# A change to a kernel

A Trainium2 kernel in raw Bass. Each change is traced through the code before it is run; then its result is given, and at the end why.

## The inputs

From the reference program:

~~~python
D_MODEL = 1024
BATCH = 1
SEQ = 512
DEPTH = 2
N_EVEN = (DEPTH + 1) // 2
N_ODD = DEPTH // 2
NORM_EPS = 1e-6
D_FF = 4 * D_MODEL
LRU_WIDTH = D_MODEL // 2
LRU_BLOCKS = 8
LRU_BLOCK = LRU_WIDTH // LRU_BLOCKS
CONV_WIDTH = 4
LRU_C = 8.0
RWKV_WIDTH = D_MODEL // 2
RWKV_HEAD = 64
RWKV_HEADS = RWKV_WIDTH // RWKV_HEAD
DECAY_LORA = 64
AAA_LORA = 64
GATE_LORA = 128
RWKV_LN_EPS = 64e-5
RWKV_COLS = 3 * RWKV_WIDTH + DECAY_LORA + AAA_LORA + GATE_LORA
AB_IN = 2 * LRU_WIDTH + RWKV_COLS
RET_HEADS = 4
RET_QK = D_MODEL
RET_V = 2 * D_MODEL
RET_DK = RET_QK // RET_HEADS
RET_DV = RET_V // RET_HEADS
RET_CHUNK = 128
RET_EPS = 1e-6
ROPE_BASE = 10000.0
RET_IN = 2 * RET_QK + 2 * RET_V
kernel_name = "hybrid_rglru_rwkv7_retention_trunk"
~~~

The reference program's inputs, by name, type and shape:

~~~text
x: float32 [1, 512, 1024]
norm_mix_pre: float32 [2, 1024]
norm_mix_post: float32 [2, 1024]
norm_ffn_pre: float32 [2, 1024]
norm_ffn_post: float32 [2, 1024]
ffn_w_in: float32 [2, 1024, 4096]
ffn_w_out: float32 [2, 4096, 1024]
ab_w_in: float32 [1, 1024, 2816]
ab_w_out: float32 [1, 1024, 1024]
lru_conv_w: float32 [1, 4, 512]
lru_conv_b: float32 [1, 512]
lru_wa: float32 [1, 8, 64, 64]
lru_ba: float32 [1, 512]
lru_wx: float32 [1, 8, 64, 64]
lru_bx: float32 [1, 512]
lru_lambda: float32 [1, 512]
rwkv_mu: float32 [1, 1792]
rwkv_w0: float32 [1, 512]
rwkv_w2: float32 [1, 64, 512]
rwkv_a0: float32 [1, 512]
rwkv_a2: float32 [1, 64, 512]
rwkv_g2: float32 [1, 128, 512]
rwkv_k_k: float32 [1, 512]
rwkv_k_a: float32 [1, 512]
rwkv_r_k: float32 [1, 512]
rwkv_ln_w: float32 [1, 512]
rwkv_ln_b: float32 [1, 512]
ret_w_in: float32 [1, 1024, 6144]
ret_w_out: float32 [1, 2048, 1024]
~~~

## The kernel

This version passes the check below. Parts that the changes do not touch are left out, as marked.

~~~python
from contextlib import ExitStack
import numpy as np
import concourse.bass as bass
from concourse import mybir
F32 = mybir.dt.float32
F32R = mybir.dt.float32r
ALU = mybir.AluOpType
ACT = mybir.ActivationFunctionType
P = 128
D = 1024
T = 512
KT = D // P
TT = T // P
FF = 4 * D
EPS = 1e-6
C = 64
# ... lines 17 to 22 stand in the diff
RET_DV = 512
CHUNK = 2048
RING = 3
QUARTERS = 4
def in_chunk(pair):
    return 4 * pair if pair else 1
def out_chunk(pair):
    return 7 + 4 * pair if pair + 1 < PAIRS else 16
AG_CHUNKS = [in_chunk(pair) + 2 for pair in range(PAIRS)]
FFN0_CHUNK = 17
SEVEN = 3
RET_CHUNK0 = FFN0_CHUNK + 11 * SEVEN + 8
# ... lines 35 to 40 left out
HALF = T // 2
V_NORM = 0
# ... lines 43 to 46 left out
NVEC = V_ONE + 1
# ... lines 48 to 105 left out
class Count:
    def __init__(self):
        self.n = [0] * 8
    def next(self, b):
        self.n[b] += 1
        return self.n[b]
    def now(self, b):
        return self.n[b]
def trunk_kernel(nc, x, weights, pairs, vectors, const, ret_const, last_gain, out):
    with ExitStack() as ctx:
        def sb(name, cols, dt=F32):
            return ctx.enter_context(nc.sbuf_tensor(name, [P] + (cols if isinstance(cols, list) else [cols]), dt))
        sems = {}
        def S(name):
            name = SERIES_OF.get(name, (name,))[0]
            if name not in sems:
                sems[name] = ctx.enter_context(nc.semaphore(name))
            return sems[name]
# ... lines 124 to 131 left out
        fT = nc.alloc_sbuf_tensor_at("fT", [P, TT, D], F32, offset=f_at)
        XH = sb("XH", [KT, T], F32R)
        XL = sb("XL", [KT, T], F32R)
        ring = (nc.sbuf_base + 31) // 32 * 32
        sb("ring", RING * 2 * CHUNK + 8)
        raw, WL, WH = [], [], []
        for i in range(RING):
            at = ring + i * 8 * CHUNK
            raw.append(nc.alloc_sbuf_tensor_at(f"raw{i}", [P, CHUNK], F32, offset=at))
            WL.append(nc.alloc_sbuf_tensor_at(f"WL{i}", [P, CHUNK], F32R, offset=at))
            WH.append(nc.alloc_sbuf_tensor_at(f"WH{i}", [P, CHUNK], F32R, offset=at + 4 * CHUNK))
        cst = sb("cst", NCONST)
        vec = sb("vec", NVEC)
# ... lines 145 to 151 stand in the diff
        start = nc.sbuf_base + (ring - nc.sbuf_base) % 2048
        sb("arena", (start - nc.sbuf_base + ARENA) // 4 + 8)
        class Place:
# ... lines 155 to 182 left out
        AH, AL = ffn("AH", [KT, T], F32R), ffn("AL", [KT, T], F32R)
        relu, squared = ffn("relu", [2, T]), ffn("squared", [2, T])
# ... lines 185 to 187 left out
        first_squared = nc.alloc_sbuf_tensor_at("first_squared", [P, 4, T], F32, offset=start + 4 * KT * T)
# ... lines 189 to 209 left out
        SC_AT, NSC = [0, 512, 896, 1152], 1280
# ... lines 211 to 216 left out
        bank = [twin[i // 2][:, i % 2 * T:(i % 2 + 1) * T] for i in range(8)]
        eye = cst[:, K_EYE:K_EYE + P]
# ... lines 219 to 223 left out
        X = [(XH[:, kt, :], XL[:, kt, :]) for kt in range(KT)]
# ... lines 225 to 257 left out
        def first_half_lo(dve, c):
            dve.wait_ge(S("half_hi"), c + 1)
            nc.vector.tensor_tensor(WL[c][:, :CHUNK // 2], raw[c][:, :CHUNK // 2], WH[c][:, :CHUNK // 2],
                                    ALU.subtract).then_inc(S("half_lo"), 1)
        def second_half_lo(dve, c):
            dve.wait_ge(S("w_hi"), c + 1)
            nc.vector.tensor_tensor(WL[c][:, CHUNK // 2:], raw[c][:, CHUNK // 2:], WH[c][:, CHUNK // 2:],
                                    ALU.subtract).then_inc(S("w_lo"), 1)
        def split_hi(act, c):
            if c < ALL_CHUNKS:
                i, n = c % RING, size(c)
                act.wait_ge(S(f"raw_loaded{i}"), c // RING * 16 + 16)
                nc.scalar.activation(WH[i][:, :n], raw[i][:, :n], ACT.Copy).then_inc(S("w_hi"), 1)
        def split_lo(dve, c):
            if c < ALL_CHUNKS:
                i, n = c % RING, size(c)
                dve.wait_ge(S("w_hi"), c + 1)
                nc.vector.tensor_tensor(WL[i][:, :n], raw[i][:, :n], WH[i][:, :n], ALU.subtract).then_inc(S("w_lo"), 1)
# ... lines 276 to 280 left out
        def split_halves_lo(dve, c, n):
# ... lines 282 to 285 left out
            nc.vector.tensor_tensor(WL[i][:, m:], raw[i][:, m:], WH[i][:, m:], ALU.subtract).then_inc(S("w_lo"), 1)
# ... lines 287 to 293 left out
        def units(pe, use, banks, ws, xs, left=0, tile_ready=None, part=None):
            for b in banks if part is None or part[0] == 0 else ():
                n = use.next(b)
                if n > 1:
                    pe.wait_ge(S(f"acc_free{b}"), n - 1)
            for k, (xh, xl) in enumerate(xs):
                if part is not None and not part[0] <= k < part[1]:
                    continue
                if tile_ready:
                    tile_ready(k)
                for b, w in zip(banks, ws):
                    wh, wl = w[k]
                    first = k == (part[0] if part else 0) and b == banks[0]
                    mm = pe.matmul(bank[b][:], wh, xh, start=(k == 0), stop=False)
                    if first and left > 0:
                        mm.then_inc(S("chunk_left"), 1)
                    mm = pe.matmul(bank[b][:], wh, xl, start=False, stop=False)
                    if first and left > 1:
                        mm.then_inc(S("chunk_left"), 1)
                    mm = pe.matmul(bank[b][:], wl, xh, start=False, stop=(k == len(xs) - 1))
                    if k == len(xs) - 1:
                        mm.then_inc(S(f"acc_full{b}"), 1)
        def token_sums(pe, b, src, first, last):
            for t in range(TT):
                mm = pe.matmul(bank[b][:, t:t + 1], src[:, t * P:(t + 1) * P], ones1, start=(first and t == 0),
                               stop=(last and t == TT - 1), skip_group_check=True)
            return mm
        def spread(pe, b, src):
            for t in range(TT):
                mm = pe.transpose(bank[b][:, t * P:(t + 1) * P], src[:, t:t + 1].to_broadcast([P, P]), eye)
            return mm
        def pre_sums_pe(pe, m):
            if m == 0:
                pe.wait_ge(S("hsq_first"), 1)
                token_sums(pe, 4, sum_a, True, True).then_inc(S("pre_sums"), 1)
                return
            pe.wait_ge(S("hsq_sum_a"), 3 * m + 3)
            token_sums(pe, 4, sum_a, True, False)
# ... lines 332 to 342 stand in the diff
            token_sums(pe, 4, sq[:, KT - 1, :], False, True).then_inc(S("post_sums"), 1)
            pe.wait_ge(S("post_rstd"), m + 1)
            spread(pe, 5, post_rstd).then_inc(S("post_spread"), 1)
        def first_tile(pe, use, m, banks, ws):
            for b in banks:
                n = use.next(b)
                if n > 1:
                    pe.wait_ge(S(f"acc_free{b}"), n - 1)
            xh, xl = X[0]
            pe.wait_ge(S("x_hi"), m * KT + 1)
            for b, w in zip(banks, ws):
# ... lines 354 to 359 left out
            for b, w in zip(banks, ws):
# ... lines 361 to 365 left out
            return tile_ready
        def square_f(act, m, kt, use, b):
            act.wait_ge(S(f"acc_free{b}"), use.next(b))
# ... lines 369 to 376 stand in the diff
            for kt in kts:
                if kt % 2 == 0:
                    act.wait_ge(S(f"x_loaded{kt // 2}"), 16)
                nc.scalar.activation(XH[:, kt, :], h[:, kt, :], ACT.Copy, scale=gain(0, 0, kt)).then_inc(S("x_hi"), 1)
# ... lines 381 to 387 stand in the diff
                                     scale=gain(layer, kind, kt)).then_inc(S("x_hi"), 1)
                nc.scalar.activation(sq[:, kt, :], h[:, kt, :], ACT.Square).then_inc(S("hsq"), 1)
        def pre_root_act(act, m):
            act.wait_ge(S("pre_sums"), m + 1)
# ... lines 392 to 400 stand in the diff
        def pre_sums_dve(dve, m):
            for i in range(3):
                dve.wait_ge(S("hsq"), m * KT + 2 * i + 3)
# ... lines 404 to 414 left out
        def pre_rstd_dve(dve, m):
            dve.wait_ge(S("pre_root"), m + 1)
            nc.vector.reciprocal(pre_rstd, pre_root).then_inc(S("pre_rstd"), 1)
# ... lines 418 to 433 left out
        def residual_dve(dve, m, post, pre=None):
            dve.wait_ge(S("post_root"), m + 1)
            nc.vector.reciprocal(post_rstd, post_root).then_inc(S("post_rstd"), 1)
# ... lines 437 to 452 left out
        def add_to_f(dve, use, b, m, first):
            n = use.next(b)
            dve.wait_ge(S(f"acc_full{b}"), n)
            if first:
                nc.vector.tensor_copy(f[:, m, :], bank[b][:]).then_inc(S(f"acc_free{b}"), 1)
            else:
                nc.vector.tensor_tensor(f[:, m, :], f[:, m, :], bank[b][:], ALU.add).then_inc(S(f"acc_free{b}"), 1)
# ... lines 460 to 465 left out
        def turn_h_act(act, t):
            act.wait_ge(S("h_turned"), t + 1)
            for n in range(2):
                to = hT[t][:, 4 * n:4 * n + 4, :]
                nc.scalar.activation(to, bank[4 + 2 * (t % 2) + n].rearrange("p (k c) -> p k c", c=P), ACT.Copy).then_inc(S("h_by_token"), 1)
        def out_by_token_pe(pe, use, c, done):
            for n, banks in enumerate(TOKEN_BANKS):
                for b in banks:
                    u = use.next(b)
                    if u > 1:
                        pe.wait_ge(S(f"acc_free{b}"), u - 1)
                for half in range(2):
                    cj = c + 4 + 2 * n + half
                    chunk_ready(pe, cj)
                    for t, b in enumerate(banks):
                        tok = slice(t * P, (t + 1) * P)
                        for k in range(4):
                            kt = 4 * half + k
                            if n == 0 and t == 0:
                                pe.wait_ge(S("a_lo"), done + kt + 1)
# ... lines 486 to 491 left out
                        if half == 1:
                            mm.then_inc(S(f"acc_full{b}"), 1)
        def out_by_token_act(act, use, c, q):
            for n, banks in enumerate(TOKEN_BANKS):
                split_hi(act, c + 6 + 2 * n)
                for t, b in enumerate(banks):
                    u = use.next(b)
                    if q == QUARTERS - 1:
                        act.wait_ge(S(f"acc_free{b}"), u)
                        if n * TT + t >= 2:
                            act.wait_ge(S("token_squares"), n * TT + t - 1)
                        nc.scalar.activation(hn[:, t % 2, :], fT[:, t, n * T:(n + 1) * T], ACT.Square,
# ... lines 504 to 511 stand in the diff
            def part(x, t, n):
                return x[:, t, n * T:(n + 1) * T]
            def stored(t):
                dve.wait_ge(S("token_rstd"), t + 1)
                for n in range(2):
                    dve.wait_ge(S("token_term"), n * TT + t + 1)
                    u, at = part(uT, t, n).rearrange("p (k c) -> p k c", c=P), hT[t][:, 4 * n:4 * n + 4, :]
                    nc.vector.scalar_tensor_tensor(at, u, post_rstd[:, t:t + 1], at, ALU.mult, ALU.add).then_inc(S("out_ready"), 1)
            for n, banks in enumerate(TOKEN_BANKS):
                split_lo(dve, c + 6 + 2 * n)
                for t, b in enumerate(banks):
                    u = use.next(b)
                    dve.wait_ge(S(f"acc_full{b}"), u)
                    if q == 0:
                        nc.vector.tensor_copy(part(fT, t, n), bank[b][:]).then_inc(S(f"acc_free{b}"), 1)
                    else:
                        nc.vector.tensor_tensor(part(fT, t, n), part(fT, t, n), bank[b][:],
                                                ALU.add).then_inc(S(f"acc_free{b}"), 1)
                    if q == QUARTERS - 1:
                        dve.wait_ge(S("gain_loaded"), 16)
                        dve.wait_ge(S(f"acc_free{b}"), u)
                        nc.vector.tensor_tensor(part(uT, t, n), part(fT, t, n), gain_row[:, n * T:(n + 1) * T],
                                                ALU.mult).then_inc(S("token_term"), 1)
                        if n:
                            dve.wait_ge(S("token_squares"), TT + t + 1)
                            nc.vector.tensor_tensor(squares[:, 2, t:t + 1], squares[:, 0, t:t + 1], squares[:, 1, t:t + 1],
                                                    ALU.add).then_inc(S("token_sum"), 1)
                            if t == 0:
                                dve.wait_ge(S("h_by_token"), 2 * TT)
                            else:
                                stored(t - 1)
                            dve.wait_ge(S("token_root"), t + 1)
                            nc.vector.reciprocal(post_rstd[:, t:t + 1],
                                                 post_root[:, t:t + 1]).then_inc(S("token_rstd"), 1)
# ... lines 546 to 559 left out
        def seven_pe(pe, use, c, q, done):
            for i, banks in enumerate(SEVEN_BANKS):
                ci = c + 4 + i
                chunk_ready(pe, ci)
                for t, b in enumerate(banks):
                    u = use.next(b)
                    if u > 1:
                        pe.wait_ge(S(f"acc_free{b}"), u - 1)
# ... lines 568 to 576 left out
                    mm.then_inc(S(f"acc_full{b}"), 1)
        def block_ready(pe, i, k, g, done):
            if i < 2:
                pe.wait_ge(S("a_lo"), done + 4 * i + k + 1)
            if i == 3:
                pe.wait_ge(S("sums_lo"), 4 * g + k + 1)
        def seven_by_feature_pe(pe, use, c, q, done):
            for i, banks in enumerate(SEVEN_BANKS):
                ci = c + 4 + i
                chunk_ready(pe, ci)
                for n, b in enumerate(banks):
                    u = use.next(b)
                    if u > 1:
                        pe.wait_ge(S(f"acc_free{b}"), u - 1)
                    for o in range(2):
                        to, j = bank[b][:, o * HALF:(o + 1) * HALF], 2 * n + o
# ... lines 593 to 601 left out
                    mm.then_inc(S(f"acc_full{b}"), 1)
        def seven_act(act, use, c, g):
            for i, banks in enumerate(SEVEN_BANKS):
# ... lines 605 to 609 left out
                if i == 0:
                    sums_high(act, g, 2)
        def sums_high(act, g, k):
            act.wait_ge(S("s_step"), 16 * g + 4 * k + 4)
            nc.scalar.activation(S_high[:, :, k, :], S_both[:], ACT.Copy).then_inc(S("sums_hi"), 1)
        def sums_low(dve, g, k):
            dve.wait_ge(S("sums_hi"), 4 * g + k + 1)
            nc.vector.tensor_tensor(S_low[:, :, k, :], S_both[:], S_high[:, :, k, :], ALU.subtract).then_inc(S("sums_lo"), 1)
        ADDENDS = (((0, 0, 1),), ((0, 0, 1),), ((1, 0, 1),), ((1, 1, -1),), ((0, 1, -1),), ((0, 1, -1),), ((1, 0, 1), (1, 1, -1)))
        added = {}
        def after_added(dve, layer, tokens, outputs, n):
            last = added.get((layer, tokens, outputs, n))
# ... lines 622 to 638 stand in the diff
                    for tokens, outputs, sign in ADDENDS[i]:
                        if layer:
                            to, block = fT[:, 2 * tokens + n, outputs * T:(outputs + 1) * T], bank[b][:]
                        else:
                            at = 4 * outputs + 2 * n
                            to = f[:, at:at + 2, tokens * HALF:(tokens + 1) * HALF]
                            block = bank[b].rearrange("p (o t) -> p o t", o=2)
                        if not after_added(dve, layer, tokens, outputs, n):
                            ins = nc.vector.tensor_scalar(to, block, float(sign), None, ALU.mult)
                        else:
# ... lines 649 to 657 stand in the diff
            a12, a22 = squared[:, k % 2, 0:HALF], squared[:, k % 2, HALF:T]
            nc.vector.tensor_tensor(S_both[:, 0, :], a22, a21, ALU.subtract).then_inc(S("s_step"), 1)
            nc.vector.tensor_tensor(S_both[:, 2, :], a11, a21, ALU.subtract).then_inc(S("s_step"), 1)
            dve.wait_ge(S("s_step"), 4 * n + 1)
            nc.vector.scalar_tensor_tensor(S_both[:, 1, :], S_both[:, 0, :], -1.0, a11, ALU.mult, ALU.subtract).then_inc(S("s_step"), 1)
            dve.wait_ge(S("s_step"), 4 * n + 3)
            nc.vector.scalar_tensor_tensor(S_both[:, 3, :], a12, -1.0, S_both[:, 1, :], ALU.mult, ALU.subtract).then_inc(S("s_step"), 1)
        WEIGHT_SUMS = tuple((g, to, k) for g in range(2 * SEVEN) for to, k in ((0, 0), (0, 2), (2, 2), (2, 3), (3, None), (3, 0), (1, None), (1, 1)))
        STEPS_BEFORE = (0, 5, 10, 14, 16)
        def weight_sum_step(pool, n):
            g, to, k = WEIGHT_SUMS[n]
            if n:
                pool.wait_ge(S("sums_moved"), 16 * n)
            at, to_sum = STORED[g // SEVEN] + 8 * (g % SEVEN) + 4, sums_of_blocks[g, to]
            if k is None:
                pool.dma_start(to_sum, sums_of_blocks[g, 2 if to == 3 else 3]).then_inc(S("sums_moved"), 16)
            elif n % 8 in (0, 2):
                pool.dma_start(to_sum, weights[at + k]).then_inc(S("sums_moved"), 16)
            else:
                pool.dma_start(to_sum, weights[at + k], accum_op=ALU.add, max_dma_last_dim=4 * CHUNK).then_inc(S("sums_moved"), 16)
        def quarter_at(c0, layer, q):
# ... lines 679 to 688 stand in the diff
                c = quarter_at(c0, layer, q)
                def a_tile(kt):
                    pe.wait_ge(S("a_lo"), done + kt + 1)
                for j in range(0, 8 if layer or q < SEVEN else 16, 2):
                    cj = c + j // 2
                    if q == 0 and j == 0:
                        chunk_ready(pe, cj + 1)
# ... lines 696 to 705 stand in the diff
                    chunk_ready(pe, cj)
                    for k in range(2):
                        left = 0 if k else 2 if q == 0 and j == 4 else 1
                        units(pe, use, [ffn_bank(q, j + k)], [columns(cj, k)], X if j < 8 else A, left,
                              a_tile if j == 8 and k == 0 else None)
                        if layer and q == 1 and j < 4 and k:
                            for t in (j, j + 1):
                                if t >= 2:
                                    pe.wait_ge(S("h_by_token"), 2 * t - 2)
                                else:
# ... lines 716 to 721 stand in the diff
                    if q < SEVEN:
                        seven_pe(pe, use, c, q, done)
                    else:
                        out_by_token_pe(pe, use, c, done)
                elif q < SEVEN:
                    seven_by_feature_pe(pe, use, c, q, done)
# ... lines 728 to 749 stand in the diff
                if q < SEVEN:
                    seven_act(act, use, c, SEVEN * layer + q)
                elif layer:
                    out_by_token_act(act, use, c, q)
# ... lines 754 to 797 stand in the diff
        ROWS = (slice(0, C), slice(C, P))
        def in_bank(name, pair):
            if pair == 0 and name in ("k", "r"):
                return 2 if name == "k" else 7
            return 1 if name in ("r", "v") else 0
        def in_unit(pe, use, name, pair, part=(0, KT)):
# ... lines 804 to 808 left out
            units(pe, use, [in_bank(name, pair)], [columns(c, half, KT, P if name == "ag" else 2 * P)], X,
                  1 if new and part[0] == 0 and (name != "k" or pair == 0) else 0, part=part)
        def in_evac(dve, use, name, pair):
            b = in_bank(name, pair)
            n = use.next(b)
            dve.wait_ge(S(f"acc_full{b}"), n)
# ... lines 815 to 818 left out
            nc.vector.tensor_tensor(dst, bank[b][:], rB[:], ALU.mult).then_inc(S(f"acc_free{b}"), 1)
            dve.wait_ge(S(f"acc_free{b}"), n)
        CH = [(i, par, j) for i in range(NCH // 2) for par in range(2) for j in range(2)]
        def square(half, i):
# ... lines 823 to 895 left out
        def y_tile(pe, pair):
            def ready(k):
                pe.wait_ge(S("yb_lo" if k else "ya_lo"), pair + 1)
            return ready
        def out_units(pe, use, pair, ms=range(KT)):
# ... lines 901 to 904 left out
            ws = [[wtile(c, k, m * P, D) for k in range(2)] for m in range(KT)]
# ... lines 906 to 980 left out
        def chunks_pe(pe, use, p):
# ... lines 982 to 1045 left out
            def over_tokens(c):
                i, par = c // 2, c % 2
                rows = ROWS[par]
                for j in range(2):
                    cols = square(j, i)
                    if c < NCH - 1:
                        to = bank[1 + par][ROWS[j], i * C:(i + 1) * C]
# ... lines 1053 to 1056 left out
                for j in range(2):
                    cols = square(j, i)
                    to = bank[6 + par][ROWS[j], i * C:(i + 1) * C]
# ... lines 1060 to 1087 left out
        def front_act(act, use, p):
# ... lines 1089 to 1105 left out
            if p:
                was("y_var")
                nc.scalar.activation(lnroot[:], bank[6][:, 0:8], ACT.Sqrt, bias=epsc[:, 1:2],
                                     scale=1.0 / C).then_inc(S("ln_root"), 1)
# ... lines 1110 to 1327 left out
        def chunks_dve(dve, use, p):
# ... lines 1329 to 1337 left out
            def copied(dst, pr, name, ready):
                need(name)
                nc.vector.tensor_copy(halves(dst), of_twin(pr)).then_inc(S(ready), 1)
# ... lines 1341 to 1430 left out
        def ret_pe(pe, use, m):
            for hd in range(RET_HEADS):
# ... lines 1433 to 1437 left out
                if hd == 0:
                    chunk_ready(pe, c + 1)
                    ready = x_tiles(pe, m)
# ... lines 1441 to 1445 left out
                else:
# ... lines 1447 to 1450 left out
                    units(pe, use, [6], cols[2:3], X, 1)
                    units(pe, use, [7], cols[3:4], X)
                    pe.wait_ge(S("y_gated"), n4)
                    for b in (2, 3, 4, 5):
                        pe.wait_ge(S(f"acc_free{b}"), use.now(b))
                for half in range(2):
                    cv = c + 2 + half
                    chunk_ready(pe, cv)
                    ahead = hd == 0 and half == 0
                    for k, ts in [(k, ts) for ts in ((0, 1), (2, 3)) for k in range(4)] if ahead else [(k, range(TT)) for k in range(4)]:
# ... lines 1461 to 1467 stand in the diff
                            if k == 0 and t == 0:
                                mm.then_inc(S("chunk_left"), 1)
# ... lines 1470 to 1474 left out
                def gate(E):
# ... lines 1476 to 1478 left out
                    units(pe, use, [E % 2], [columns(cg, E % 2)], X, 1 if E % 2 == 0 else 0)
# ... lines 1480 to 1492 left out
                for E in range(4):
                    dv = slice(E * P, (E + 1) * P)
                    for J in range(TT):
                        to, at = bank[2 + E][:, J * P:], slice(SC_AT[J], SC_AT[J] + T - J * P)
# ... lines 1497 to 1500 left out
                        mm = pe.matmul(to, VL[:, J, dv], SH[:, at], start=False, stop=(J == TT - 1),
                                       skip_group_check=True)
# ... lines 1503 to 1511 left out
                def b_tile(hd):
                    def ready(k):
# ... lines 1514 to 1525 left out
                if hd == RET_LAST:
                    for half in range(2):
# ... lines 1528 to 1530 left out
                        ws = [columns(co, j % 4, 4, T) + columns(co + 1, j % 4, 4, T) for j in js]
# ... lines 1532 to 1539 left out
        def ret_act(act, use, m):
            for hd in range(RET_HEADS):
# ... lines 1542 to 1557 left out
                for t in range(TT):
                    nc.scalar.activation(VH[:, t, :], bank[2 + t][:], ACT.Copy,
                                         scale=pre_rstd[:, t:t + 1]).then_inc(S("v_hi"), 1)
                def gate(E):
                    act.wait_ge(S(f"acc_free{E % 2}"), use.next(E % 2))
# ... lines 1563 to 1570 left out
                for E in range(4):
# ... lines 1572 to 1574 left out
                    nc.scalar.activation(ysq[:, E % 2, :], bank[2 + E][:], ACT.Square).then_inc(S("ysq_ready"), 1)
                gate(2)
                act.wait_ge(S("ysq_used"), hd + 1)
                nc.scalar.activation(post_root, bank[6][:, 0:TT], ACT.Sqrt, bias=epsc[:, 0:1],
                                     scale=1.0 / RET_DV).then_inc(S("y_root"), 1)
# ... lines 1580 to 1586 left out
                split_hi(act, c + 8)
                if hd < RET_LAST:
                    for b in ret_out_banks(hd):
                        use.next(b)
                    split_hi(act, c + 9)
                    continue
                for j in range(KT):
                    square_f(act, m, j, use, ret_out_banks(hd)[j])
                    if j in (1, 3, 5):
                        split_hi(act, c + 9 + j // 2)
            post_root_act(act, m)
# ... lines 1598 to 1604 stand in the diff
            for hd in range(RET_HEADS):
                n4 = 4 * hd
                c = RET_AT[hd]
                here = hd % 2
                if hd:
                    split_lo(dve, c + 2)
                def qk_low(i):
                    for k in range(2):
                        dve.wait_ge(S("qk_hi"), n4 + 2 * i + k + 1)
                        nc.vector.tensor_tensor(qkL[here][i][:, k, :], qk[here][i][:, k, :], qkH[here][i][:, k, :],
                                                ALU.subtract).then_inc(S("qk_lo"), 1)
                for i, dst in enumerate(qk[here]):
                    b = 6 * i
                    n0, n1 = use.next(b), use.next(b + 1)
                    dve.wait_ge(S(f"acc_full{b}"), n0)
                    dve.wait_ge(S(f"acc_full{b + 1}"), n1)
# ... lines 1621 to 1625 left out
                    nc.vector.tensor_tensor(rt[:, 2, :], two[:], cos, ALU.mult).then_inc(S(f"acc_free{b + 1}"), 1)
                    nc.vector.tensor_tensor(rt[:, 3, :], one[:], sin, ALU.mult).then_inc(S(f"acc_free{b}"), 1)
                    dve.wait_ge(S(f"acc_free{b + 1}"), n1)
                    dve.wait_ge(S(f"acc_free{b}"), n0)
                    nc.vector.tensor_tensor(dst[:, 0, :], rt[:, 0, :], rt[:, 1, :], ALU.subtract).then_inc(S("qk_rotated"), 1)
# ... lines 1631 to 1637 left out
                for t in range(TT):
                    dve.wait_ge(S("v_hi"), n4 + t + 1)
                    nc.vector.scalar_tensor_tensor(VL[:, t, :], bank[2 + t][:], pre_rstd[:, t:t + 1], VH[:, t, :],
                                                   ALU.mult, ALU.subtract).then_inc(S("v_lo"), 1)
                def gate_out(E):
                    n = use.next(E % 2)
                    dve.wait_ge(S(f"acc_full{E % 2}"), n)
                    nc.vector.tensor_tensor(sg[:, E, :], bank[E % 2][:], rB[:],
                                            ALU.mult).then_inc(S(f"acc_free{E % 2}"), 1)
# ... lines 1647 to 1652 left out
                for J in range(TT):
                    at = slice(SC_AT[J], SC_AT[J] + T - J * P)
                    dve.wait_ge(S("s_hi"), n4 + J + 1)
                    nc.vector.tensor_tensor(SL[:, at], Sc[:, at], SH[:, at], ALU.subtract).then_inc(S("s_lo"), 1)
# ... lines 1657 to 1668 left out
                nc.vector.reciprocal(post_rstd, post_root).then_inc(S("y_inv"), 1)
# ... lines 1670 to 1673 left out
                for E in range(5):
# ... lines 1675 to 1678 left out
                    if E:
                        dve.wait_ge(S("y_hi"), n4 + E)
                        nc.vector.tensor_tensor(BL[here][:, E - 1, :], yv[here][:, E - 1, :], BH[here][:, E - 1, :],
                                                ALU.subtract).then_inc(S("y_lo"), 1)
# ... lines 1683 to 1700 left out
        def _(sync):
            sync.dma_start(vec[:], vectors).then_inc(S("vec_loaded"), 16)
# ... lines 1703 to 1713 left out
            for c in range(2, ALL_CHUNKS):
                if c >= RING:
                    sync.wait_ge(S("chunk_left"), c - RING + 2)
                for g in range(2 * SEVEN):
                    if c == FFN_AT[g // SEVEN][g % SEVEN] + 4:
                        sync.wait_ge(S("sums_moved"), 16 * 8 * (g + 1))
                sync.dma_start(raw[c % RING][:, :size(c)], chunk_source(c)).then_inc(S(f"raw_loaded{c % RING}"), 16)
            for t in range(TT):
                for n in range(2):
                    sync.wait_ge(S("out_ready"), 2 * t + n + 1)
                    to = out[t * P:(t + 1) * P, n * T:(n + 1) * T].rearrange("p (k c) -> p k c", c=P)
                    sync.dma_start(to, hT[t][:, 4 * n:4 * n + 4, :]).then_inc(S("out_stored"), 16)
            sync.wait_ge(S("out_stored"), 2 * TT * 16)
        @program.gpsimd
        def _(pool):
# ... lines 1729 to 1734 stand in the diff
            nc.gpsimd.memset(BDx[:], 0.0).then_inc(S("blocks_zero"), 1)
            for p in range(2):
                pool.dma_start(pp[p][:], pairs[p]).then_inc(S(f"pp_loaded{p}"), 16)
            for p in range(PAIRS):
                front_pool(pool, p)
                chunks_pool(pool, p)
            for m in range(3):
                if m == 1:
                    pool.wait_ge(S("chunk_left"), FFN_AT[0][SEVEN] + 1)
# ... lines 1744 to 1753 left out
                if m == 2:
                    pool.wait_ge(S("sums_lo"), 4 * 2 * SEVEN)
# ... lines 1756 to 1787 left out
        def _(act):
            use = Count()
            act.wait_ge(S("eps"), 2)
            act.wait_ge(S("vec_loaded"), 16)
            act.wait_ge(S("sp_abs"), 1)
            nc.scalar.activation(sp[:, 2, :], sp[:, 1, :], ACT.Exp, scale=-1.0).then_inc(S("sp_exp"), 1)
# ... lines 1794 to 1803 left out
            pre_root_act(act, 0)
            split_hi(act, 2)
            pre_copy_act(act, 0)
            nc.scalar.activation(epsc[:, 2:3], epsc[:, 0:1], ACT.Sigmoid).then_inc(S("sigmoid_table"), 1)
# ... lines 1808 to 1812 left out
            ab_uses(use)
            last_out_act(act, use)
            for m, run, c0, layer, kind in ((1, ffn_act, FFN0_CHUNK, 0, 2), (2, ret_act, RET_CHUNK0, 1, 0),
# ... lines 1816 to 1824 stand in the diff
        @program.vector
        def _(dve):
            use = Count()
# ... lines 1828 to 1833 stand in the diff
            steps = [0]
            def step(ins):
                ins.then_inc(S("sp_step"), 1)
                steps[0] += 1
                dve.wait_ge(S("sp_step"), steps[0])
            def power_step(k):
                step(V.scalar_tensor_tensor(sp[:, 7, :], sp[:, 7, :], 1.0 / k, sp[:, 6, :], ALU.add, ALU.mult))
            dve.wait_ge(S("sp_exp"), 1)
            step(V.tensor_scalar(sp[:, 3, :], sp[:, 2, :], 2.0, None, ALU.add))
            step(V.reciprocal(sp[:, 4, :], sp[:, 3, :]))
            step(V.tensor_tensor(sp[:, 5, :], sp[:, 4, :], sp[:, 2, :], ALU.mult))
            step(V.tensor_tensor(sp[:, 6, :], sp[:, 5, :], sp[:, 5, :], ALU.mult))
# ... lines 1846 to 1872 left out
            V.tensor_tensor(sum_a, sum_a, sum_b, ALU.add).then_inc(S("hsq_first"), 1)
# ... lines 1874 to 1877 left out
            dve.wait_ge(S("rb_ready"), 1)
            for j, (U, dst) in enumerate(((Ur, lora), (Uk, gate_in))):
                n = use.next(j)
                dve.wait_ge(S(f"acc_full{j}"), n)
                V.tensor_tensor(U[:, 1:], bank[j][:], rB[:], ALU.mult).then_inc(S(f"acc_free{j}"), 1)
                dve.wait_ge(S(f"acc_free{j}"), n)
                if j:
                    dve.wait_ge(S("lora_mixed"), 1)
                V.tensor_tensor(mixdiff[:], U[:, 0:T], U[:, 1:T + 1], ALU.subtract).then_inc(S("lora_diff"), 1)
                dve.wait_ge(S("lora_diff"), j + 1)
                V.scalar_tensor_tensor(dst[:], mixdiff[:], vec[:, V_MU_LORA + j:V_MU_LORA + j + 1], U[:, 1:T + 1],
# ... lines 1889 to 1891 left out
            last_out_dve(dve, use)
            residual_dve(dve, 0, (0, 1), (0, 2))
            for m, c0, layer, kind, post, pre in ((1, FFN0_CHUNK, 0, 2, (0, 3), (1, 0)), (2, RET_CHUNK0, 1, 0, (1, 1), (1, 2)),
# ... lines 1895 to 1902 stand in the diff
                if post:
                    residual_dve(dve, m, post, pre)
def tile_rows(w, rows, cols):
# ... lines 1906 to 1908 left out
def weight_stream(a):
# ... lines 1910 to 1912 left out
    W2 = D // 2
# ... lines 1914 to 1920 left out
        chunks.append(np.concatenate([ag, ag], axis=1))
# ... lines 1922 to 1995 left out
~~~

## The check

Each version is built for the chip and then run in the instruction-level simulator with its race detector on. The run must end, and the outputs must be finite and agree with the reference within bounds. A version can fail by a data race, a semaphore race, a deadlock, NaN or inf, wrong values, a read of memory that it has not written, or a refusal by the build. The simulator fills memory that was never written with NaN and refuses most reads of bytes that still belong to an earlier tile.

## Change 1, to the kernel above

~~~diff
--- before.py
+++ after.py
@@ -17,6 +17,7 @@
 NCH = T // C
 PAIRS = 4
 LRU_C = 8.0
+MLP_SCALE = 2.0 ** -10
 LN_EPS = 64e-5
 EXP_HALF = float(np.exp(-0.5))
 RET_HEADS = 4
@@ -145,7 +146,7 @@
         rB = sb("rB", T)
         small = sb("small", [4, TT])
         pre_root, pre_rstd, post_root, post_rstd = (small[:, i, :] for i in range(4))
-        epsc = sb("epsc", 3)
+        epsc = sb("epsc", 5)
         sp = sb("sp", [12, PAIRS])
         squares = sb("squares", [3, TT])
         ARENA = 88512
@@ -332,11 +333,14 @@
             pe.wait_ge(S("hsq_sum_b"), 3 * m + 3)
             token_sums(pe, 4, sum_b, False, True).then_inc(S("pre_sums"), 1)
         def pre_spread_pe(pe, m):
-            pe.wait_ge(S("pre_rstd"), m + 1)
+            pe.wait_ge(S("pre_rstd"), m // 2 + 1)
             spread(pe, 5, pre_rstd).then_inc(S("pre_spread"), 1)
         def post_norm_pe(pe, m):
             pe.wait_ge(S("fsq_sum_a"), 3 * m + 3)
             token_sums(pe, 4, sum_a, True, False)
+            if m == 1:
+                pe.wait_ge(S("pre_root"), m + 1)
+                pe.matmul(bank[4][:, 0:TT], eye, pre_root, start=False, stop=False, skip_group_check=True)
             pe.wait_ge(S("fsq_sum_b"), 2 * m + 2)
             token_sums(pe, 4, sum_b, False, False)
             pe.wait_ge(S("fsq"), m * KT + KT)
@@ -369,8 +373,11 @@
             nc.scalar.activation(sq[:, kt, :], f[:, kt, :], ACT.Square).then_inc(S("fsq"), 1)
         def post_root_act(act, m):
             act.wait_ge(S("post_sums"), m + 1)
-            nc.scalar.activation(post_root, bank[4][:, 0:TT], ACT.Sqrt, bias=epsc[:, 0:1],
-                                 scale=1.0 / D).then_inc(S("post_root"), 1)
+            if m == 1:
+                nc.scalar.activation(post_root, bank[4][:, 0:TT], ACT.Sqrt, scale=1.0 / D).then_inc(S("post_root"), 1)
+            else:
+                nc.scalar.activation(post_root, bank[4][:, 0:TT], ACT.Sqrt, bias=epsc[:, 0:1],
+                                     scale=1.0 / D).then_inc(S("post_root"), 1)
         def h_is_ready(eng, m, kt):
             eng.wait_ge(S("h_odd" if kt % 2 else "h_even"), m * KT // 2 + kt // 2 + 1)
         def first_high(act, kts):
@@ -381,7 +388,15 @@
         def first_squares(act, kts):
             for kt in kts:
                 nc.scalar.activation(sq[:, kt, :], h[:, kt, :], ACT.Square).then_inc(S("hsq"), 1)
+        def mlp_floor_act(act, m, layer):
+            act.wait_ge(S("pre_sums"), m + 1)
+            act.wait_ge(S("eps"), 4)
+            to = MLP_SCALE ** 2 * (EPS if layer else EPS * D) ** 0.5
+            nc.scalar.activation(pre_root, bank[4][:, 0:TT], ACT.Square, bias=epsc[:, 3 + layer:4 + layer],
+                                 scale=to / D).then_inc(S("pre_root"), 1)
         def pre_tiles_act(act, m, layer, kind):
+            if kind == 2:
+                act.wait_ge(S("gains_scaled"), 2)
             for kt in range(KT):
                 h_is_ready(act, m - 1, kt)
                 nc.scalar.activation(XH[:, kt, :], h[:, kt, :], ACT.Copy,
@@ -392,9 +407,11 @@
             nc.scalar.activation(pre_root, bank[4][:, 0:TT], ACT.Sqrt, bias=epsc[:, 0:1],
                                  scale=1.0 / D).then_inc(S("pre_root"), 1)
         def pre_copy_act(act, m):
-            act.wait_ge(S("pre_spread"), m + 1)
+            act.wait_ge(S("pre_spread"), m // 2 + 1)
             nc.scalar.activation(rB[:], bank[5][:], ACT.Copy).then_inc(S("rb_ready"), 1)
         def x_low(dve, m, layer, kind, kt):
+            if kind == 2:
+                dve.wait_ge(S("gains_scaled"), 2)
             dve.wait_ge(S("x_hi"), m * KT + kt + 1)
             nc.vector.scalar_tensor_tensor(XL[:, kt, :], h[:, kt, :], gain(layer, kind, kt), XH[:, kt, :],
                                            ALU.mult, ALU.subtract).then_inc(S("x_lo"), 1)
@@ -504,8 +521,9 @@
                                              accum_out=squares[:, n, t:t + 1]).then_inc(S("token_squares"), 1)
                         if n:
                             act.wait_ge(S("token_sum"), t + 1)
+                            act.wait_ge(S("pre_root"), PAIRS)
                             nc.scalar.activation(post_root[:, t:t + 1], squares[:, 2, t:t + 1], ACT.Sqrt,
-                                                 bias=epsc[:, 0:1], scale=1.0 / D).then_inc(S("token_root"), 1)
+                                                 bias=pre_root[:, t:t + 1], scale=1.0 / D).then_inc(S("token_root"), 1)
                     if t == 1:
                         split_hi(act, c + 7 + 2 * n)
         def out_by_token_dve(dve, use, c, q):
@@ -622,17 +640,15 @@
             if last:
                 dve.wait_ge(S(f"acc_free{last[0]}"), last[1])
             return last
-        def seven_dve(dve, use, c, q, layer, done):
+        def seven_dve(dve, use, c, q, layer, made):
             g = SEVEN * layer + q
-            sums_low(dve, g, 1)
-            activation_sums(dve, g, 2, done)
             for i, banks in enumerate(SEVEN_BANKS):
                 if i == 1:
                     sums_low(dve, g, 3)
                 split_halves_lo(dve, c + 6 + i, 7 * g + i)
                 if i == 0:
                     sums_low(dve, g, 2)
-                    activation_sums(dve, g, 3, done)
+                    activation_sums(dve, g, 3, made)
                 for n, b in enumerate(banks):
                     u = use.next(b)
                     dve.wait_ge(S(f"acc_full{b}"), u)
@@ -649,9 +665,9 @@
                             ins = nc.vector.tensor_tensor(to, to, block, ALU.add if sign > 0 else ALU.subtract)
                         added[layer, tokens, outputs, n] = b, u
                     ins.then_inc(S(f"acc_free{b}"), 1)
-        def activation_sums(dve, g, k, done):
+        def activation_sums(dve, g, k, made):
             n = 4 * g + k
-            dve.wait_ge(S("a_square"), done + 4 + k + 1)
+            dve.wait_ge(S(f"acc_free{made[4 + k][0]}"), made[4 + k][1])
             if n:
                 dve.wait_ge(S("sums_lo"), n)
             a11, a21 = first_squared[:, k, 0:HALF], first_squared[:, k, HALF:T]
@@ -679,10 +695,16 @@
             return FFN_AT[layer][q]
         def ffn_bank(q, j):
             return j + 2 if q == 0 and j in (4, 5) else j % 4
-        def split_after(q, j):
-            if q == 0 and j < 4:
-                return 3 if j == 3 else None
+        def split_at(q, j):
+            if q == 0 and j < 8:
+                return {4: 3, 5: 4, 6: 5}.get(j)
             return j // 2 + 2 if j % 2 == 0 else None
+        def square_of(seven, j):
+            return (first_squared[:, j, :], HALF) if seven and j < 4 else (squared[:, j % 2, :], T)
+        def low_of_square(dve, j, done, seven):
+            square, n = square_of(seven, j)
+            dve.wait_ge(S("a_hi"), done + j + 1)
+            nc.vector.tensor_tensor(AL[:, j, :n], square[:, :n], AH[:, j, :n], ALU.subtract).then_inc(S("a_lo"), 1)
         def ffn_pe(pe, use, c0, m, layer):
             for q in range(QUARTERS):
                 done = 8 * QUARTERS * layer + 8 * q
@@ -696,10 +718,8 @@
                         ws = [columns(cj + k // 2, k % 2) for k in range(4)]
                         ready = x_tiles(pe, m)
                         first_tile(pe, use, m, range(4), ws)
-                        units(pe, use, range(4), ws, X, 0, ready, (1, 7))
+                        units(pe, use, range(4), ws, X, 0, ready, (1, KT))
                         pre_sums_pe(pe, m)
-                        units(pe, use, range(4), ws, X, 0, ready, (7, 8))
-                        pre_spread_pe(pe, m)
                         continue
                     if q == 0 and j == 2:
                         continue
@@ -716,6 +736,8 @@
                                     for b in (4 + 2 * t, 5 + 2 * t):
                                         pe.wait_ge(S(f"acc_free{b}"), use.now(b))
                                 turn_h_pe(pe, t)
+                if q == 0:
+                    pe.wait_ge(S("pre_root"), m + 1)
                 if layer:
                     if q == 1:
                         pe.wait_ge(S("h_by_token"), 2 * TT)
@@ -728,22 +750,34 @@
             if not layer:
                 post_norm_pe(pe, m)
         def ffn_act(act, use, c0, m, layer):
+            made = []
             for q in range(QUARTERS):
                 c = quarter_at(c0, layer, q)
-                for j in range(8 if layer or q < SEVEN else 16):
+                g, seven = SEVEN * layer + q, q < SEVEN
+                for j in range(8 if layer or seven else 16):
                     b = ffn_bank(q, j)
-                    if q < SEVEN and j in (5, 6):
-                        sums_high(act, SEVEN * layer + q, j - 5)
                     if j < 8:
-                        act.wait_ge(S(f"acc_free{b}"), use.next(b))
-                        n = HALF if q < SEVEN and j < 4 else T
+                        if split_at(q, j):
+                            split_hi(act, c + split_at(q, j))
+                        if seven and j in (5, 6):
+                            sums_high(act, g, j - 5)
+                        u = use.next(b)
+                        act.wait_ge(S(f"acc_full{b}"), u)
+                        made.append((b, u))
+                        if len(made) > 2:
+                            act.wait_ge(S(f"acc_free{made[-3][0]}"), made[-3][1])
+                        nc.scalar.activation(relu[:, j % 2, :], bank[b][:], ACT.Relu).then_inc(S("relu_made"), 1)
+                        n = square_of(seven, j)[1]
+                        act.wait_ge(S("relu_made"), len(made) + 8 * QUARTERS * layer)
                         nc.scalar.activation(AH[:, j, :n], relu[:, j % 2, :n], ACT.Square).then_inc(S("a_hi"), 1)
+                        if q == 0 and j == 3:
+                            mlp_floor_act(act, m, layer)
                     elif q == QUARTERS - 1:
                         square_f(act, m, j - 8, use, b)
                     else:
                         use.next(b)
-                    if split_after(q, j):
-                        split_hi(act, c + split_after(q, j))
+                    if j >= 8 and split_at(q, j):
+                        split_hi(act, c + split_at(q, j))
                     if layer and q == 1 and j in (1, 3):
                         turn_h_act(act, j - 1)
                         turn_h_act(act, j)
@@ -754,44 +788,50 @@
             if not layer:
                 post_root_act(act, m)
         def ffn_dve(dve, use, c0, m, layer):
-            dve.wait_ge(S("rb_ready"), m + 1)
             for q in range(QUARTERS):
                 done = 8 * QUARTERS * layer + 8 * q
                 c = quarter_at(c0, layer, q)
                 g, seven = SEVEN * layer + q, q < SEVEN
+                made = []
                 for j in range(8 if layer or seven else 16):
                     b = ffn_bank(q, j)
                     if j < 8:
                         u = use.next(b)
-                        dve.wait_ge(S(f"acc_full{b}"), u)
-                        if j >= 2:
-                            dve.wait_ge(S("a_lo"), done + j - 1)
-                        nc.vector.scalar_tensor_tensor(relu[:, j % 2, :], bank[b][:], 0.0, rB[:], ALU.max,
-                                                       ALU.mult).then_inc(S(f"acc_free{b}"), 1)
-                        dve.wait_ge(S(f"acc_free{b}"), u)
-                        n, square = T, squared[:, j % 2, :]
-                        if seven and j < 4:
-                            n, square = HALF, first_squared[:, j, :]
+                        made.append((b, u))
+                        dve.wait_ge(S("relu_made"), done + j + 1)
+                        if q == 0 and j == 0:
+                            dve.wait_ge(S("pre_sums"), m + 1)
                         if g + j // 6:
                             dve.wait_ge(S("s_step"), 16 * g + (4 * (j - 5) if j >= 6 and seven else 0))
-                        nc.vector.tensor_tensor(square, relu[:, j % 2, :], relu[:, j % 2, :], ALU.mult).then_inc(S("a_square"), 1)
-                        dve.wait_ge(S("a_square"), done + j + 1)
-                        dve.wait_ge(S("a_hi"), done + j + 1)
-                        nc.vector.tensor_tensor(AL[:, j, :n], square[:, :n], AH[:, j, :n], ALU.subtract).then_inc(S("a_lo"), 1)
+                        if j >= 2 and not seven:
+                            dve.wait_ge(S("a_lo"), done + j - 1)
+                        square, n = square_of(seven, j)
+                        nc.vector.tensor_tensor(square, relu[:, j % 2, :], bank[b][:], ALU.mult).then_inc(S(f"acc_free{b}"), 1)
+                        if split_at(q, j):
+                            split_lo(dve, c + split_at(q, j))
+                        if q == 0 and 0 < j < 4:
+                            low_of_square(dve, j - 1, done, seven)
                         if seven and j == 5:
                             sums_low(dve, g, 0)
-                        if seven and j in (4, 5):
-                            activation_sums(dve, g, j - 4, done)
+                            activation_sums(dve, g, 1, made)
+                        if seven and j == 7:
+                            sums_low(dve, g, 1)
+                        if q or j > 2:
+                            low_of_square(dve, j, done, seven)
+                        if seven and j == 4:
+                            activation_sums(dve, g, 0, made)
+                        if seven and j == 7:
+                            activation_sums(dve, g, 2, made)
                     else:
                         for tokens in range(2):
                             after_added(dve, layer, tokens, (j - 8) // 4, (j - 8) % 4 // 2)
                         add_to_f(dve, use, b, j - 8, q == 0)
                         if q == QUARTERS - 1 and j in (12, 14):
                             post_sum_dve(dve, m, j // 2 - 6)
-                    if split_after(q, j):
-                        split_lo(dve, c + split_after(q, j))
+                    if j >= 8 and split_at(q, j):
+                        split_lo(dve, c + split_at(q, j))
                 if seven:
-                    seven_dve(dve, use, c, q, layer, done)
+                    seven_dve(dve, use, c, q, layer, made)
                 elif layer:
                     out_by_token_dve(dve, use, c, q)
         UNITS = {"k": (0, 1), "r": (0, 0), "v": (1, 0), "ax": (1, 1), "ag": (2, 0)}
@@ -1461,7 +1501,7 @@
                         kt = half * 4 + k
                         wh, wl = (w[cv % RING][:, k * T:(k + 1) * T] for w in (WH, WL))
                         if ahead and (k, ts) == (0, (2, 3)):
-                            pe.wait_ge(S("rb_ready"), m + 1)
+                            pe.wait_ge(S("rb_ready"), m // 2 + 1)
                         for t in ts:
                             tok = slice(t * P, (t + 1) * P)
                             mm = pe.matmul(bank[2 + t][:], XH[:, kt, tok], wh, start=(kt == 0), stop=False)
@@ -1598,7 +1638,7 @@
         def ret_dve(dve, use, m):
             cos, sin = rc[:, R_COS:R_COS + T], rc[:, R_SIN:R_SIN + T]
             dve.wait_ge(S("rc_loaded"), 16)
-            dve.wait_ge(S("rb_ready"), m + 1)
+            dve.wait_ge(S("rb_ready"), m // 2 + 1)
             nc.vector.tensor_tensor(cos, cos, rB[:], ALU.mult).then_inc(S("turn_scaled"), 1)
             nc.vector.tensor_tensor(sin, sin, rB[:], ALU.mult).then_inc(S("turn_scaled"), 1)
             dve.wait_ge(S("turn_scaled"), 2)
@@ -1729,6 +1769,9 @@
             nc.gpsimd.memset(rB[:], 0.0).then_inc(S("zeros_ready"), 1)
             nc.gpsimd.memset(epsc[:, 0:1], EPS).then_inc(S("eps"), 1)
             nc.gpsimd.memset(epsc[:, 1:2], LN_EPS).then_inc(S("eps"), 1)
+            for layer in range(2):
+                to = MLP_SCALE ** 2 * (EPS if layer else EPS * D) ** 0.5
+                nc.gpsimd.memset(epsc[:, 3 + layer:4 + layer], EPS * to).then_inc(S("eps"), 1)
             for U, w in ((Ur, 1), (Uk, 1), (Uv, 1), (Uax, 3)):
                 nc.gpsimd.memset(U[:, 0:w], 0.0).then_inc(S("edge_zero"), 1)
             nc.gpsimd.memset(BDa[:], 0.0).then_inc(S("blocks_zero"), 1)
@@ -1816,9 +1859,9 @@
                                             (3, ffn_act, FFN1_CHUNK, 1, 2)):
                 pre_tiles_act(act, m, layer, kind)
                 split_hi(act, c0 + 2)
-                pre_root_act(act, m)
-                pre_copy_act(act, m)
                 if m == 2:
+                    pre_root_act(act, m)
+                    pre_copy_act(act, m)
                     ret_act(act, use, m)
                 else:
                     ffn_act(act, use, c0, m, layer)
@@ -1828,6 +1871,9 @@
             V = nc.vector
             dve.wait_ge(S("vec_loaded"), 16)
             V.memset(ones1, 1.0).then_inc(S("ones_ready"), 1)
+            for layer in range(2):
+                gains = vec[:, V_NORM + (layer * 4 + 2) * KT:V_NORM + (layer * 4 + 3) * KT]
+                V.tensor_scalar(gains, gains, MLP_SCALE, None, ALU.mult).then_inc(S("gains_scaled"), 1)
             lam = vec[:, V_LAM:V_LAM + PAIRS]
             V.tensor_scalar(sp[:, 0, :], lam, -1.0, 0.0, ALU.mult, ALU.max).then_inc(S("sp_max"), 1)
             V.scalar_tensor_tensor(sp[:, 1, :], lam, -1.0, lam, ALU.mult, ALU.max).then_inc(S("sp_abs"), 1)
@@ -1895,8 +1941,8 @@
                                                   (3, FFN1_CHUNK, 1, 2, None, None)):
                 pre_sums_dve(dve, m)
                 split_lo(dve, c0 + 2)
-                pre_rstd_dve(dve, m)
                 if m == 2:
+                    pre_rstd_dve(dve, m)
                     ret_dve(dve, use, m)
                 else:
                     ffn_dve(dve, use, c0, m, layer)
~~~

### Trace

1. The diff, in order.
 - `MLP_SCALE` is added and `epsc` grows from 3 to 5 columns.
 - `pre_spread_pe` and `pre_copy_act` count by `m // 2 + 1`; `post_norm_pe` adds an `eye` matmul of `pre_root` into bank 4 for m=1.
 - `post_root_act` drops its bias for m=1; `mlp_floor_act` is new and writes `pre_root`.
 - `gains_scaled` waits enter `pre_tiles_act` and `x_low`; the token root takes `pre_root` as bias.
 - `seven_dve` and `activation_sums` take `made` and wait on `acc_free` in place of `a_square`.
 - `split_at`, `square_of` and `low_of_square` are new; `ffn_pe` drops the spread and waits on `pre_root`.
 - `ffn_act` now makes `relu` from PSUM; `ffn_dve` makes the square as relu times bank and calls `low_of_square`.
 - The retention waits on `rb_ready` now count by `m // 2 + 1`; Pool memsets `epsc` columns 3 and 4; DVE scales two gain blocks; the main loops keep root, rstd and copy only for m=2.

2. Is the new arithmetic right? With u the unnormalised product and s the scale, relu(u)·u is the square without rstd². Post-norm epsilon must become EPS·s⁴·(sums/D+EPS)². `mlp_floor_act` computes (sums·to/D + EPS·to)² with to² = s⁴·EPS for layer 1, and s⁴·EPS·D for layer 0, where the matmul adds it before the factor 1/D. Both match. The 2^-10 gain multiplication is exact apart from underflow.

3. Do the counts agree? `pre_root` goes 1 (m=0), 2 (floor), 3 (m=2), 4 (floor). The waits are m+1 and `PAIRS`=4. `pre_rstd`, `pre_spread` and `rb_ready` each reach 2 at m=2, and 2//2+1=2. `eps` reaches 4, and Pool alone raises it; the wait for 2 still covers columns 0 and 1, which come first. These counts close.

4. Are the new operands written first? `epsc[:, 3:5]` is memset and waited for by `eps` ≥ 4. The bias operands are [P,1]. The matmul takes F32 `eye` and `pre_root` after `pre_root` ≥ 2. The scaled gains are ordered for Act by `gains_scaled` ≥ 2 and for DVE by the same wait in `x_low`. The index of `gain` is in left-out lines.

5. Can bank 4 collide? Act reads it in the floor after `pre_sums`, and PE waits for `pre_root` ≥ m+1 before the seven products. In quarter 0, `ffn_bank` gives banks 0 to 3, then 6, 7, 2, 3, so bank 4 is untouched until then. DVE and Act on one acc bank: Act's relu raises `relu_made`, and DVE waits `relu_made` ≥ done+j+1 before its own read. No two engines overlap in that bank.

6. Can Act and DVE block each other in quarter 0? Act j=0 and j=1 need only `acc_full`; j=2 waits for the `acc_free` of j=0, which DVE raises after `pre_sums`. PE raises `pre_sums` after its first units, with `sum_a` already made by `pre_sums_dve` and `sum_b` made on Pool by `pre_sums_pool`. At j=4 DVE makes sums 0, Act at j=5 takes `s_step` 4, and DVE at j=5 takes `sums_hi` 1. Progress holds.

7. Is the `relu` ring guarded? Act at j overwrites slot j%2. The DVE reader of j-2 is covered by `act.wait_ge(S(f"acc_free{made[-3][0]}"), made[-3][1])`. Act's own square of j-2 precedes the relu of j-1, whose completion Act awaited through `relu_made`, and Act is strict FIFO. That closes.

8. What went with the removed DVE block? It held `dve.wait_ge(S("a_square"), done + j + 1)` between the square and the subtraction that reads it. The new writer is `nc.vector.tensor_tensor(square, relu[:, j % 2, :], bank[b][:], ALU.mult).then_inc(S(f"acc_free{b}"), 1)`. The reader in `low_of_square` is preceded only by `dve.wait_ge(S("a_hi"), done + j + 1)`. Does `a_hi` imply that the square is written?

9. Act raises `a_hi` for j after `relu_made` of j, from `relu` alone. Before it Act has awaited `acc_free` for j-2, not for j. So `a_hi` can be met before the DVE square of j has even started.

10. By hand, m=1, q=0. j=0: square into `first_squared[:, 0, :]`, bank 0. j=1: wait `relu_made` ≥ 2, which needs no `acc_free`; square 1; then `low_of_square(0)` waits `a_hi` ≥ 1 and reads `first_squared[:, 0, :256]`. No wait on `acc_free0` lies between. At j=3, square 3 is followed by low 2 and low 3; low 3 needs `a_hi` ≥ 4, for which Act awaited only j=1's free.

11. A middle trip, q=1, j=1: there is no split, so the square into `first_squared[:, 1, :]` is directly followed by `low_of_square(1)`. `a_hi` ≥ 10 can already stand. Last quarter, j=7: the square goes into `squared[:, 1, :]` and is read by the next DVE instruction; the `a_lo` wait there covers j=5 only.

12. Could DVE queue order suffice? The Trainium skill's VectorE page says that its drain does not make a same-engine read after write safe, with stale tail columns measured, and that a semaphore removes it. `activation_sums` itself waits on `acc_free{made[...]}` for its reads of the same squares, but at j=4 and later, after the low subtraction. The order is missing.

13. One more place: at j=5 `activation_sums(dve, g, 1, made)` is issued before low 5, and j=7 rewrites `squared[:, 1, :]` after only `s_step` ≥ 16g+8, so low 5's read is no longer covered by a semaphore. This is a same-engine write after read, weaker than step 10.

14. Weighing: algebra, counts, banks and progress hold. The square-to-low read after write on DVE lacks a completion wait in every quarter, first at m=1, j=1. The forecast is a report from the race detector on that read, ahead of any value comparison.

Verdict before the run: it fails with a data race (chance of passing: 8 in 100).

### Result

The version failed with a data race.

~~~text
RaceCondition: Single-core race (core 0)
READ(first_squared_112) without proper synchronization with prior op WRITE(first_squared_112) which is DVE instruction #408, but this READ is only synchronized with DVE instructions through #406.
Prior Instruction I-12015 : DVE TensorTensor wait:S[pre_sums]>=2 out=[dt.float32@first_squared_112_set:[[2048, 128], [1, 512]]] in=[dt.float32@relu_107_set:[[1024, 128], [1, 512]], dt.float32@bank0_set:[[1024, 128], [1, 512]]] op=AluOpType.mult  update:S[acc_free0]++1
Current Instruction I-12019 : DVE TensorTensor wait:S[a_hi]>=1 out=[dt.float32r@AL_106_set:[[4096, 128], [1, 256]]] in=[dt.float32@first_squared_112_set:[[2048, 128], [1, 256]], dt.float32r@AH_105_set:[[4096, 128], [1, 256]]] op=AluOpType.subtract  update:S[a_lo]++1
~~~

## Trying a fix

Step 10 found this fault: write I-12015 is its square for j=0, with DVE number 408 and update acc_free0; read I-12019 is low 0, which waits only for a_hi>=1 and is synchronized through 406. Steps 9 and 11 cover the other calls of low_of_square.

~~~diff
--- before.py
+++ after.py
@@ -702,6 +702,7 @@
         def square_of(seven, j):
             return (first_squared[:, j, :], HALF) if seven and j < 4 else (squared[:, j % 2, :], T)
-        def low_of_square(dve, j, done, seven):
+        def low_of_square(dve, j, done, seven, made):
             square, n = square_of(seven, j)
+            dve.wait_ge(S(f"acc_free{made[j][0]}"), made[j][1])
             dve.wait_ge(S("a_hi"), done + j + 1)
             nc.vector.tensor_tensor(AL[:, j, :n], square[:, :n], AH[:, j, :n], ALU.subtract).then_inc(S("a_lo"), 1)
@@ -811,5 +812,5 @@
                             split_lo(dve, c + split_at(q, j))
                         if q == 0 and 0 < j < 4:
-                            low_of_square(dve, j - 1, done, seven)
+                            low_of_square(dve, j - 1, done, seven, made)
                         if seven and j == 5:
                             sums_low(dve, g, 0)
@@ -818,5 +819,5 @@
                             sums_low(dve, g, 1)
                         if q or j > 2:
-                            low_of_square(dve, j, done, seven)
+                            low_of_square(dve, j, done, seven, made)
                         if seven and j == 4:
                             activation_sums(dve, g, 0, made)
~~~

Each low subtraction now waits for the acc_free count its square raises; DVE has issued that square already, so no cycle arises. The wait in low 6 also covers step 13: square 6 follows low 5 in DVE order, so square 7 starts after low 5 has finished. No increment or space is added. The remaining risk is a later fault, hidden so far, in the moved floor, the root or a left-out overlap. Chance of passing: 77 in 100.

The patched version passed the check.

The run confirms that ordering each low subtraction after its own square ends the race, and that the values agree; no chip ran the patched version. This is a cure: the wait needs the square's own completion. It gives up only the overlap of a low with its square, which the removed `a_square` wait also forbade. At low 5 in quarters 0 to 2 the wait is redundant, since `activation_sums(dve, g, 1, made)` already awaits square 5.

## Why change 1 failed

The rule is that an earlier place in the DVE queue orders no read after write; the read needs a wait that can be met only after the write has completed, or an explicit drain between the two. It comes from the race detector and the VectorE page. Before the change, `dve.wait_ge(S("a_square"), done + j + 1)` gave it.

On a chip, the page's one intervening DVE op may make the reported pair harmless, as square 1 stands between. In the last quarter at odd j, low directly follows its square and reads all 512 columns, tail included, so stale data is possible there (not run).

The trace in hindsight. Steps 8 to 10 decided it. Step 12 is false on one point: at j=5 `activation_sums(dve, g, 1, made)` waits for the `acc_free` of square 5 before low 5, not after it, as step 13's own order shows. So in quarters 0 to 2 low 5 is covered; the other lows are not, and the forecast stands. Step 12 also leaves out the page's remedy of one intervening DVE op, which bears on step 10's pair at j=1 but not on step 11's j=7 in the last quarter.

The gap that step 13 names stands in the failing code, though no message shown reports it: `s_step` ≥ 16g+8 comes from sums issued before low 5. The patch closes it through the wait in low 6.

The failing run stopped before it could test all of steps 2 to 7. The patched version keeps the lines they argue from and passes, which agrees with them; step 4 left the index of `gain` to left-out lines.

To carry over. When a change moves a producer's increment to another semaphore and deletes the old wait, check every reader of that buffer, on the same DVE queue too, for a wait that can be met only once the producer, or a later compute instruction in its queue, has completed, or, on that same queue, for an explicit drain. Another engine's semaphore computed from the same input counts only if that engine awaited such a completion first.
